# A change to a kernel

A Trainium2 kernel in raw Bass. Each change is traced through the code before it is run; then its result is given, and at the end why.

## The inputs

From the reference program:

~~~python
D_MODEL = 1024
BATCH = 1
SEQ = 512
DEPTH = 1
DEC_BATCH = 1
DEC_SEQ = 32
PAST_LEN = 256
CHUNK = 64
Q_BLOCK = 128
HEAD_DIM = 64
N_HEADS_A = 8
N_HEADS_B = 8
WIDTH_A = N_HEADS_A * HEAD_DIM
WIDTH_B = N_HEADS_B * HEAD_DIM
IDX_HEADS = 8
IDX_DIM = 64
TOPK_MAX = 256
ROPE_THETA = 500000.0
EPS = 1e-6
NEG_INF = -1e30
D_IN = 4 * WIDTH_A + IDX_HEADS * IDX_DIM + IDX_DIM + IDX_HEADS + 4 * WIDTH_B + 2 * D_MODEL
kernel_name = "dsa_stickbreaking_gated_hybrid_step"
_drawn_inputs = setup_inputs
def setup_inputs(seed: int = 0) -> dict:
    key = jax.random.key(seed)
    ks = jax.random.split(key, 16)
    nrm = lambda k, shape, scale: jax.random.normal(k, shape, jnp.float32) * scale
    return {
        "x_prompt": nrm(ks[0], (BATCH, SEQ, D_MODEL), 1.0),
        "x_sample": nrm(ks[1], (DEC_BATCH, DEC_SEQ, D_MODEL), 1.0),
        "cache_a_k": nrm(ks[2], (DEPTH, DEC_BATCH, PAST_LEN, N_HEADS_A, HEAD_DIM), 1.0),
        "cache_a_v": nrm(ks[3], (DEPTH, DEC_BATCH, PAST_LEN, N_HEADS_A, HEAD_DIM), 1.0),
        "cache_idx_k": nrm(ks[4], (DEPTH, DEC_BATCH, PAST_LEN, IDX_DIM), 1.0),
        "cache_b_k": nrm(ks[5], (DEPTH, DEC_BATCH, PAST_LEN, N_HEADS_B, HEAD_DIM), 1.0),
        "cache_b_v": nrm(ks[6], (DEPTH, DEC_BATCH, PAST_LEN, N_HEADS_B, HEAD_DIM), 1.0),
        "norm_g": 1.0 + nrm(ks[7], (DEPTH, D_MODEL), 0.02),
        "w_in": nrm(ks[8], (DEPTH, D_MODEL, D_IN), D_MODEL ** -0.5),
        "q_norm_g": 1.0 + nrm(ks[9], (DEPTH, HEAD_DIM), 0.02),
        "k_norm_g": 1.0 + nrm(ks[10], (DEPTH, HEAD_DIM), 0.02),
        "idx_k_norm_g": 1.0 + nrm(ks[11], (DEPTH, IDX_DIM), 0.02),
        "w_a_out": nrm(ks[12], (DEPTH, WIDTH_A, D_MODEL), WIDTH_A ** -0.5),
        "w_b_out": nrm(ks[13], (DEPTH, WIDTH_B, D_MODEL), WIDTH_B ** -0.5),
        "w_o": nrm(ks[14], (DEPTH, D_MODEL, D_MODEL), D_MODEL ** -0.5),
    }
def setup_inputs(seed=0):
    import zlib
    import numpy as np
    out = dict(_drawn_inputs(seed))
    spreads = {}
    factors = {'cache_b_k': 3.033, 'norm_g': 2.844, 'q_norm_g': 8.0, 'idx_k_norm_g': 2.759}
    for name, (base, spread) in spreads.items():
        noise = np.random.default_rng([zlib.crc32(name.encode()), seed]).standard_normal(out[name].shape)
        drawn = base * np.exp(spread * noise) if base else spread * noise
        out[name] = __import__('jax').numpy.asarray(drawn.astype(out[name].dtype))
    for name, factor in factors.items():
        out[name] = (out[name] * factor).astype(out[name].dtype)
    return out
~~~

## The kernel

This version passes the check below. Parts that the changes do not touch are left out, as marked.

~~~python
from contextlib import ExitStack
import numpy as np
import concourse.bass as bass
from concourse import mybir
F32 = mybir.dt.float32
F32R = mybir.dt.float32r
BF16 = mybir.dt.bfloat16
ALU = mybir.AluOpType
ACT = mybir.ActivationFunctionType
AX = mybir.AxisListType
P = 128
D = 1024
KC = D // P
SEQ, DEC, PAST = 512, 32, 256
NT = SEQ + DEC
HALF_NT = NT // 2
H, HD = 8, 64
PAIRS = H // 2
W = H * HD
# ... lines 20 to 30 left out
UC = 256
# ... lines 32 to 44 left out
PACK = 1280
KIND = {"vb": "tm", "ka": "tm", "qa": "tm", "va": "tm", "kb": "fm", "qb": "fm", "ub": "fm", "ua": "fm"}
COL = {"vb": VB, "kb": KB, "qb": QB, "ka": KA, "qa": QA, "va": VA, "ua": UA, "ub": UB}
UNITS = [(n, KIND[n[:2]]) for n in ("vb0", "vb1", "ka0", "ka1", "kb0", "kb1", "qb0", "qb1", "ub0", "qa0", "qa1", "ub1",
# ... lines 49 to 54 left out
FAST = [f"gate{d}" for d in range(3, D // P)]
# ... lines 56 to 58 left out
U = {name: i for i, (name, _) in enumerate(UNITS)}
GROUPS = []
# ... lines 61 to 68 left out
def groups_of(*names):
    return [g for n in names for g in range(FIRST_GROUP[U[n]], LAST_GROUP[U[n]] + 1)]
STEPS = [(p, blocks) for p in range(PAIRS) for blocks in ((3,), (2,), (1, 0))]
N_STEPS = len(STEPS) + 1
# ... lines 73 to 76 left out
B_SLOTS = 2 * (N_STEPS + 2)
B_FILL = groups_of("qb1", "ub0", "qa0", "qa1", "ub1", "ua0", "ua1")[:B_SLOTS]
POST_B = groups_of("va0")
A_FILL = groups_of("va1", "gate0", "gate1")
U_GROUPS = groups_of("ub0", "ub1", "ua0", "ua1")
assert DOT_FILL + PRE_B + B_FILL + POST_B + A_FILL == list(range(FIRST_GROUP[U["vb1"]] + 4, len(GROUPS)))
# ... lines 83 to 86 left out
TWOS = (N_STEPS + 1) // 2
def a_fill(d):
    return A_FILL[2 * d:2 * d + 2]
def steps_of(d):
    return [t for t in (2 * d, 2 * d + 1) if 0 <= t < N_STEPS]
# ... lines 92 to 102 left out
for _g in range(len(GROUPS)):
    if _g in DOT_FILL:
        BANK.append((6, 7, 4, 5)[DOT_FILL.index(_g) % 4])
    elif _g in PRE_B:
        BANK.append((6, 7, 2, 3)[PRE_B.index(_g) % 4])
    elif _g in B_FILL:
        BANK.append((7, 2, 3)[B_FILL.index(_g) % 3])
    elif _g in POST_B:
        BANK.append((7, 6)[POST_B.index(_g) % 2])
    elif _g in A_FILL:
        _k = A_FILL.index(_g)
# ... lines 114 to 126 left out
def raw_count(u):
    return 16 * (u // 2 + 1)
# ... lines 129 to 132 left out
def sample_units(name):
    return sum(UNITS[v][1] == "tm" for v in range(U[name] + 1))
def big_index(u):
    return sum(kind != "mix" for _, kind in UNITS[:u])
ITEMS = ([("iq", p) for p in range(PAIRS)] + [("ik", 0), ("is", 0)]
# ... lines 138 to 142 left out
ITEM_BANK = [n % 6 for n in range(len(ITEMS))]
# ... lines 144 to 149 left out
OUT_BANK = [4, 5, 6, 7, 0, 1, 2, 3]
FORMS = {"b11": 0, "t1": 1, "t3": 2, "t2": 3, "t4": 4, "b22": 5, "b21": 6}
QUAD = {"b11": 0, "b12": 1, "b22": 2, "b21": 3}
PARTS = [("b11",), ("t1", "t3"), ("t2", "t4"), ("b22", "b21")]
QUARTER = KC * UC // 4
SLOT = 7 * QUARTER
# ... lines 156 to 161 stand in the diff
def build(nc, x_kw_qi, cache_a_k, cache_a_v, cache_idx_k, cache_b_k, cache_b_v, q_norm_g, k_norm_g,
          idx_k_norm_g, rope_const, w_units, w_mixes,
          y_fm, new_a_k_p, new_a_v_p, new_idx_k_p, new_b_k_fm, new_b_v_p,
          new_a_k_s, new_a_v_s, new_idx_k_s, new_b_v_s):
    with ExitStack() as ctx:
        place = [(nc.sbuf_base + 63) // 64 * 64]
        def sb_at(name, cols, dt, at):
            return nc.alloc_sbuf_tensor_at(name, [P, cols], dt, offset=at)
        def sb(name, cols, dt=F32):
            at = place[0]
            place[0] += (4 * cols + 31) // 32 * 32
            return sb_at(name, cols, dt, at)
        def sem(name):
            return ctx.enter_context(nc.semaphore(name))
        def by(c, ap):
            return ap.rearrange("p (c n) -> p c n", c=c)
        xhi = by(KC, sb("xhi", KC * NT, F32R)[:, :])
        xlo = by(KC, sb("xlo", KC * NT, F32R)[:, :])
        raw = by(2, sb("raw", 2 * KC * UC)[:, :])
# ... lines 181 to 186 left out
        q_flat = sb("q_flat", H * NT)[:, :]
        qP = by(PAIRS, q_flat[:, 0:PAIRS * NT])
        at_k = place[0]
        kT = by(PAIRS, sb("kT", PAIRS * KEYS)[:, :])
        at_tm = place[0]
# ... lines 192 to 197 left out
        wk_flat = sb("wk", 5 * PACK)[:, :]
        wk = by(5, wk_flat)
# ... lines 200 to 204 left out
        bias = sb("bias", PACK)[:, :]
# ... lines 206 to 230 left out
        stages = [by(4, sb_at(f"stage{k}", 4 * CHUNK_COLS, F32, at)[:, :]) for k, at in enumerate((at_tm, at_wk))]
        fhi = by(KC, sb_at("fhi", KC * FIRST, F32R, at_v)[:, :])
        flo = by(KC, sb_at("flo", KC * FIRST, F32R, at_v + 4 * KC * FIRST)[:, :])
        assert at_v + 8 * KC * FIRST <= at_tm and 16 * CHUNK_COLS <= 16 * PACK
# ... lines 235 to 240 left out
        iq_flat = sb_at("iq_flat", H * NT, F32R, at_q)[:, :]
# ... lines 242 to 244 left out
        ikT = by(2, sb_at("ikT", 2 * KEYS, F32R, at_k)[:, :])
        relus = by(4, wk_flat[:, 0:4 * SEQ])
        sig = wk_flat[:, 0:2048].rearrange("p (d r n) -> p d r n", d=2, r=2)
        rest = wk_flat[:, 2048:4096].rearrange("p (d r n) -> p d r n", d=2, r=2)
        aT = wk_flat[:, 4096:6144].rearrange("p (d r n) -> p d r n", d=2, r=2)
        start_z = wk_flat[:, 6144:6400].bitcast(BF16)
        later = start_z[:, 3 * P:4 * P]
        prob = wk_flat[:, 0:2048].rearrange("p (d r n) -> p d r n", d=2, r=2)
        probT = wk_flat[:, 2048:4096].rearrange("p (d r n) -> p d r n", d=2, r=2)
        v_flat = sb_at("gates_v", 7 * W, F32, at_v)[:, :]
        gates = ([by(2, wk_flat[:, c:c + 2 * NT]) for c in (4096, 4096 + 2 * NT, 0, 2 * NT, 4 * NT)]
                 + [by(2, v_flat[:, c:c + 2 * NT]) for c in (0, 2 * NT, 4 * NT)])
        ohi_a = by(PAIRS, sb_at("ohi_a", PAIRS * NT, F32R, at_tm)[:, :])
        ohi_b = by(PAIRS, sb_at("ohi_b", PAIRS * NT, F32R, at_bias)[:, :])
        olo = by(2 * PAIRS, sb_at("olo", 2 * PAIRS * NT, F32R, at_o)[:, :])
        mhi, mlo = xhi, xlo
        res = by(KC, sb_at("res", KC * NT, F32, at_q)[:, :])
        half_x = KC // 2 * HALF_NT
        s_hi, s_lo = {}, {}
# ... lines 264 to 277 stand in the diff
        assert at_q + 8 * SLOT <= at_tm and at_whi + 8 * SLOT <= at_v
        PS = ctx.enter_context(nc.psum_tensor("PS", [P, 8 * 512], F32))
        ps = by(8, PS[:, :])
        flat = PS[:, :]
        x_in = [sem(f"x_in{c}") for c in range(KC)]
        f_in, x0_in, x_hi0 = sem("f_in"), sem("x0_in"), sem("x_hi0")
        raw_ready = [sem("raw_ready0"), sem("raw_ready1")]
        const_in, cache_i_in, cache_bk_in, cache_bv_in, cache_ak_in, cache_av_in, res_in = (
            sem(n) for n in ("const_in", "cache_i_in", "cache_bk_in", "cache_bv_in", "cache_ak_in", "cache_av_in",
                             "res_in"))
        w_hi, w_lo, const_ready = (sem(n) for n in ("w_hi", "w_lo", "const_ready"))
        x_sq, x_added, x_ss, x_mean, x_rs = (sem(n) for n in ("x_sq", "x_added", "x_ss", "x_mean", "x_rs"))
        x_hi, x_lo, f_hi, f_lo, x_st = (sem(n) for n in ("x_hi", "x_lo", "f_hi", "f_lo", "x_st"))
        f_hi0, chunk_done, xs_scaled, xn_hi, xn_lo = (
            sem(n) for n in ("f_hi0", "chunk_done", "xs_scaled", "xn_hi", "xn_lo"))
        kw_done, kw_raw_out, qi_done, qi_out, qi_rows = (
            sem(n) for n in ("kw_done", "kw_raw_out", "qi_done", "qi_out", "qi_rows"))
        r_wide_ready, rb_done, rb_out = (sem(n) for n in ("r_wide_ready", "rb_done", "rb_out"))
        sample_rows, group_done, group_act, group_dve = (
            sem(n) for n in ("sample_rows", "group_done", "group_act", "group_dve"))
        kw_tr, kw_out, ki_ss, ki_rs, i_rows = (sem(n) for n in ("kw_tr", "kw_out", "ki_ss", "ki_rs", "i_rows"))
        item_done, item_hi, item_lo, item_out = (sem(n) for n in ("item_done", "item_hi", "item_lo", "item_out"))
        dot_done, relu_done, acc_done = (sem(n) for n in ("dot_done", "relu_done", "acc_done"))
        topk_step, bias_done, bias_rep = (sem(n) for n in ("topk_step", "bias_done", "bias_rep"))
        k_rows, q_rows = sem("k_rows"), sem("q_rows")
        squared, summed_up, rooted, neg_done = (sem(n) for n in ("squared", "summed_up", "rooted", "neg_done"))
        z_begun, z_done, sig_done, scan_done, a_done, at_done, at_out, pv_done, pv_out = (
            sem(n) for n in ("z_begun", "z_done", "sig_done", "scan_done", "a_done", "at_done", "at_out", "pv_done", "pv_out"))
        lg_done, mx_done, e_done, p_done, pt_done, pt_out, av_done, av_out = (
            sem(n) for n in ("lg_done", "mx_done", "e_done", "p_done", "pt_done", "pt_out", "av_done", "av_out"))
# ... lines 308 to 315 stand in the diff
        st_ki, st_kb, st_vb, st_ka, st_va, st_y = (sem(n) for n in ("st_ki", "st_kb", "st_vb", "st_ka", "st_va", "st_y"))
        act_chain, dve_chain, pool_chain = sem("act_chain"), sem("dve_chain"), sem("pool_chain")
        def wview(buf, uu):
            return by(2 * EC if UNITS[uu][1] == "mix" else KC, buf[:, uu % 2, 0:unit_cols(uu)])
        def rows_p(ap):
            ap = ap.rearrange("a b s h d -> (a b s) (h d)") if len(ap.shape) == 5 else ap.rearrange("a b s d -> (a b s) d")
# ... lines 322 to 324 left out
        def halved(h):
            return slice(HALF_NT * h, HALF_NT * (h + 1))
# ... lines 327 to 334 left out
        def group_out_wait(eng, g):
            eng.wait_ge(group_act if ON_ACT[g] else group_dve, outs_by(ON_ACT[g], g))
# ... lines 337 to 340 left out
        def _(sp):
            def load_unit(name):
                uu = U[name]
                if uu >= 2 and UNITS[uu - 2][1] == "fast":
                    sp.wait_ge(f_lo_done, len(PARTS) * (fast_index(uu - 2) + 1))
                elif uu >= 2:
                    sp.wait_ge(w_lo, direct_index(uu - 2) + 1)
                src = w_mixes[int(name[3:])] if UNITS[uu][1] == "mix" else w_units[big_index(uu)]
                sp.dma_start(raw[:, uu % 2, 0:unit_cols(uu)], src).then_inc(raw_ready[uu % 2], 16)
# ... lines 350 to 372 left out
            group_out_wait(sp, LAST_GROUP[U["vb1"]])
# ... lines 374 to 381 left out
            group_out_wait(sp, LAST_GROUP[U["kb1"]])
# ... lines 383 to 386 left out
            sp.dma_start(rows_p(new_a_k_p), tm[:, 0:4, W:2 * W]).then_inc(st_ka, 16)
            sp.dma_start(rows_s(new_a_k_s), tm[0:DEC, 4, W:2 * W]).then_inc(st_ka, 16)
            for name in ("ua0", "ua1", "va0", "va1"):
                load_unit(name)
            sp.wait_ge(z_done, N_STEPS)
# ... lines 392 to 394 left out
            sp.wait_ge(pv_done, N_STEPS)
# ... lines 396 to 398 left out
            group_out_wait(sp, LAST_GROUP[U["va1"]])
            sp.dma_start(rows_p(new_a_v_p), vals[:, 0:4, :]).then_inc(st_va, 16)
            sp.dma_start(rows_s(new_a_v_s), vals[0:DEC, 6, :]).then_inc(st_va, 16)
# ... lines 402 to 404 left out
            for name, _ in UNITS[U["gate2"]:]:
                load_unit(name)
                if name == "mix2":
                    sp.wait_ge(f_done, len(PRODUCTS) * len(FAST))
                    sp.dma_start(res, x_kw_qi.rearrange("c p n -> p c n")[:, :, 1:FIRST_AT]).then_inc(res_in, 16)
            for g in range(2 * KC):
                e, h = divmod(g, 2)
                sp.wait_ge(y_out, g + 1)
                sp.dma_start(y_fm[:, e, halved(h)], res[:, e, halved(h)]).then_inc(st_y, 16)
# ... lines 414 to 418 left out
        def _(pe):
# ... lines 420 to 482 left out
            def group(g):
                uu, part = GROUPS[g]
# ... lines 485 to 488 left out
                if bank_before(g) is not None:
                    group_out_wait(pe, bank_before(g))
# ... lines 491 to 525 left out
            def item(n):
# ... lines 527 to 539 left out
                last.then_inc(item_done, 1)
# ... lines 541 to 559 left out
            def z(t):
# ... lines 561 to 565 left out
                if t < len(STEPS) and t % 3 == 0:
                    group_out_wait(pe, FIRST_GROUP[U[f"qb{t // 6}"]] + 2 * (t // 3 % 2) + 1)
# ... lines 568 to 632 left out
            for t in range(N_STEPS + 2):
# ... lines 634 to 636 left out
                if t >= 2:
                    if t == 2:
                        group_out_wait(pe, max(g for g in range(B_FILL[0]) if BANK[g] == 6))
                        pe.wait_ge(cache_bv_in, 16)
                        pe.wait_ge(sample_rows, sample_units("vb1"))
                        group_out_wait(pe, LAST_GROUP[U["vb1"]])
# ... lines 643 to 651 left out
            pe.wait_ge(sig_done, N_STEPS)
            pe.wait_ge(at_out, N_STEPS)
            for bank in (2, 3):
                group_out_wait(pe, max(g for g in B_FILL if BANK[g] == bank))
# ... lines 656 to 664 left out
            def logits(t):
                if t == 0:
                    pe.wait_ge(item_out, len(ITEMS) - len(I_ITEMS))
                if t >= 2:
                    pe.wait_ge(mx_done, t - 1)
# ... lines 670 to 688 left out
                last.then_inc(lg_done, 1)
# ... lines 690 to 702 left out
            def weigh_a(t):
                if t == 0:
                    group_out_wait(pe, LAST_GROUP[U["va0"]])
                    group_out_wait(pe, A_FILL[1])
                if t == 2 * 3:
                    group_out_wait(pe, LAST_GROUP[U["va1"]])
# ... lines 709 to 714 left out
            for d in range(TWOS):
                fill = a_fill(d)
                for t in steps_of(d):
                    if d >= 2 and t == 2 * d:
                        group_out_wait(pe, a_fill(d - 1)[1])
                    logits(t)
                for k in range(2):
                    if d >= 1:
                        turn(2 * d - 2 + k, prob, p_done, pt_out, pt_done)
                    if k == 1 and d >= 1:
                        pe.wait_ge(mx_done, 2 * d + 1)
# ... lines 726 to 742 left out
            def fast_gate(i):
                banks = FAST_BANKS[i % 2]
                for n, form, block_, b in PRODUCTS:
                    part = [form in p for p in PARTS].index(True)
                    pe.wait_ge(f_lo_done, len(PARTS) * i + part + 1)
# ... lines 748 to 752 left out
                    elif n == "p5":
                        if i == 0:
                            pe.wait_ge(s_low, 3)
# ... lines 756 to 763 left out
                    elif n == "p7":
                        pe.wait_ge(f_act, 4 * i + 3)
                        if i == 0:
                            pe.wait_ge(s3_low, 1)
                    elif n == "p2":
                        if i >= 2:
                            pe.wait_ge(f_dve, 3 * (i - 2) + 3)
                        else:
                            pe.wait_ge(pt_out, N_STEPS)
# ... lines 773 to 786 left out
            def mix(d):
                uu = U[f"mix{d}"]
                pe.wait_ge(w_lo, direct_index(uu) + 1)
                if d == 0:
                    pe.wait_ge(f_dve, 3 * len(FAST))
                elif d == 1:
                    pe.wait_ge(f_act, 4 * len(FAST))
# ... lines 794 to 819 left out
            pe.wait_ge(w_lo, direct_index(U["out0"]) + 1)
# ... lines 821 to 826 left out
            for g in range(3, 2 * KC):
                if g % 4 == 0:
                    pe.wait_ge(w_lo, direct_index(U[f"out{g // 4}"]) + 1)
# ... lines 830 to 833 left out
        def _(act):
            chain = [0]
            def link(ins):
                chain[0] += 1
                ins.then_inc(act_chain, 1)
                act.wait_ge(act_chain, chain[0])
            def w_high(name):
                uu = U[name]
                act.wait_ge(raw_ready[uu % 2], raw_count(uu))
                if uu >= 2:
# ... lines 844 to 847 left out
                    elif kind == "fast":
                        act.wait_ge(f_done, len(PRODUCTS) * (len(FAST) - 1))
# ... lines 850 to 854 left out
                act.activation(whi[:, uu % 2, 0:n], raw[:, uu % 2, 0:n], ACT.Copy).then_inc(w_hi, 1)
# ... lines 856 to 858 left out
            for c in range(KC):
                if c == 0:
                    act.wait_ge(x0_in, 16)
                    act.activation(xhi[:, 0, halved(0)], x_of(0)[:, halved(0)], ACT.Copy, scale=gain_of(0)).then_inc(x_hi0, 1)
# ... lines 863 to 866 left out
                if c == 0:
                    act.activation(xhi[:, 0, halved(1)], x_of(0)[:, halved(1)], ACT.Copy, scale=gain_of(0)).then_inc(x_hi, 1)
                else:
                    act.activation(xhi[:, c, :], x_of(c), ACT.Copy, scale=gain_of(c)).then_inc(x_hi, 1)
# ... lines 871 to 885 left out
            def normed_high(c):
# ... lines 887 to 891 left out
                act.activation(xhi[:, c, :], x_of(c), ACT.Copy).then_inc(xn_hi, 1)
# ... lines 893 to 896 left out
            for h in range(2):
                act.wait_ge(kw_done, h + 1)
                act.activation(kw_raw[:, halved(h)], ps[0:KW, 6 + h, 0:HALF_NT], ACT.Copy).then_inc(kw_raw_out, 1)
# ... lines 900 to 911 left out
            def evacuate(g):
                uu, part = GROUPS[g]
# ... lines 914 to 940 left out
            def sigmoid_u(g):
                k = U_GROUPS.index(g)
                act.wait_ge(group_done, g + 1)
                if k >= 1:
                    group_out_wait(act, U_GROUPS[k - 1])
# ... lines 946 to 949 left out
            def filled(g):
                if ON_ACT[g]:
                    evacuate(g)
                elif UNITS[GROUPS[g][0]][0][0] == "u":
                    sigmoid_u(g)
                unit_next(g)
# ... lines 956 to 958 left out
            for n in I_ITEMS:
                kind, p = ITEMS[n]
                act.wait_ge(item_done, n + 1)
# ... lines 962 to 987 left out
            def square_tile(t, c, k, name):
                n = TILES[t][1]
                group_out_wait(act, FIRST_GROUP[U[name]] + t)
# ... lines 991 to 995 left out
            for k, g in enumerate(PRE_B):
                filled(g)
# ... lines 998 to 1035 left out
            for t in range(N_STEPS + 2):
                mine = b_fill(t)
                if t < N_STEPS:
                    sigmoids(t)
                if t + 1 < N_STEPS:
                    begin_z(t + 1)
                filled(mine[0])
                query_squares(2 * t)
                if 1 <= t <= N_STEPS:
                    turned(t - 1, aT, at_done, pv_done, at_out)
                filled(mine[1])
                query_squares(2 * t + 1)
            def item(n):
                kind, p = ITEMS[n]
                act.wait_ge(item_done, n + 1)
# ... lines 1051 to 1055 left out
                elif kind == "ak":
                    ins = act.activation(kT[:, p, 0:SEQ], bank, ACT.Copy)
                elif kind == "qs":
# ... lines 1059 to 1062 left out
            filled(POST_B[0])
            for n in K_ITEMS:
                item(n)
            filled(POST_B[1])
# ... lines 1067 to 1069 left out
            for g in POST_B[2:-1]:
                filled(g)
            evacuate(POST_B[-1])
            def exps(t):
                act.wait_ge(mx_done, t + 1)
# ... lines 1075 to 1077 left out
                for r in range(2):
                    for i in step_blocks(t):
                        o, n = (0, SKEYS) if i == "s" else (BLOCK_COL[i], n_keys(i))
                        pr = prob[:, t % 2, r, o:o + n]
                        last = act.activation(pr, pr, ACT.Exp, bias=nmx[:, k:k + 1], accum_out=esum[:, k:k + 1])
                        k += 1
# ... lines 1084 to 1090 stand in the diff
            def high_a(c):
                if c == 0:
                    act.wait_ge(f_done, len(PRODUCTS) * (len(FAST) - 1) + AT["p7"])
# ... lines 1094 to 1099 stand in the diff
            act.wait_ge(st_ka, 32)
            def filled_a(d, k):
                for g in a_fill(d)[k:k + 1]:
                    if ON_ACT[g]:
                        evacuate(g)
            for d in range(TWOS):
                now, ago = steps_of(d), steps_of(d - 1)
                if ago:
                    turned(ago[0], probT, pt_done, av_done, pt_out)
                exps(now[0])
                if d == TWOS - 1:
                    act.activation(top[:, 0, 0:2], unity, ACT.Sigmoid)
                filled_a(d, 0)
                if ago:
                    turned(ago[1], probT, pt_done, av_done, pt_out)
                filled_a(d, 1)
                if len(now) == 2:
                    exps(now[1])
                if d == 0:
                    unit_next(POST_B[-1])
# ... lines 1120 to 1127 stand in the diff
                    act.wait_ge(raw_ready[uu % 2], raw_count(uu))
                    if i >= 2:
                        act.wait_ge(f_done, len(PRODUCTS) * (i - 1))
                    elif i == 1:
# ... lines 1132 to 1137 stand in the diff
                    src = raw[:, uu % 2, QUARTER * QUAD[first]:QUARTER * QUAD[first] + n]
                else:
                    act.wait_ge(t_done, 3 * i + (1 if first == "t1" else 3))
                    src = slots_t[i % 2][:, o:o + n]
                act.activation(slots_hi[i % 2][:, o:o + n], src, ACT.Copy).then_inc(f_hi_done, 1)
            turned(N_STEPS - 1, probT, pt_done, av_done, pt_out)
            fast_high(0, 0)
            act.wait_ge(pt_done, N_STEPS)
            act.wait_ge(gates_done, gates_counted(EARLY_GATES, 0))
            act.activation(by(2, gates[EARLY_GATES][:, 0, :]), ps[:, 0:2, 0:HALF_NT], ACT.Sigmoid).then_inc(gates_sig, 1)
            for part in range(1, len(PARTS)):
# ... lines 1149 to 1155 stand in the diff
                bank = ps[:, FAST_BANKS[i % 2]["b" if product == "p5" else "a"], 0:HALF_NT]
                act.activation(gates[EARLY_GATES + 1 + i][:, f, halved(h)], bank, ACT.Copy).then_inc(f_act, 1)
            def next_high(i, part):
                if i + 1 < len(FAST):
                    fast_high(i + 1, part)
                elif part in (1, 3):
                    w_high(f"mix{part // 2}")
            for i in range(len(FAST)):
# ... lines 1164 to 1172 left out
                if i == len(FAST) - 1:
# ... lines 1174 to 1176 left out
                if i < EARLY_GATES:
                    group_out_wait(act, LAST_GROUP[U[f"gate{i}"]])
# ... lines 1179 to 1190 left out
        def _(dve):
            chain = [0]
            def link(ins):
                chain[0] += 1
                ins.then_inc(dve_chain, 1)
                dve.wait_ge(dve_chain, chain[0])
            def w_low(name):
                uu = U[name]
                dve.wait_ge(w_hi, direct_index(uu) + 1)
                n = unit_cols(uu)
                dve.tensor_tensor(wlo[:, uu % 2, 0:n], raw[:, uu % 2, 0:n], whi[:, uu % 2, 0:n].bitcast(F32),
                                  ALU.subtract).then_inc(w_lo, 1)
            def x_low(c):
# ... lines 1204 to 1208 left out
                dve.scalar_tensor_tensor(xlo[:, c, :], x_of(c), gain_of(c), xhi[:, c, :].bitcast(F32),
                                         ALU.mult, ALU.subtract).then_inc(x_lo, 1)
# ... lines 1211 to 1214 left out
                dve.tensor_tensor(flo[:, c, :], first_of(c), fhi[:, c, :].bitcast(F32), ALU.subtract).then_inc(f_lo, 1)
            def x_sums(c):
# ... lines 1217 to 1219 left out
                else:
                    dve.wait_ge(x_added, c)
                    last = dve.tensor_tensor(x_sum[:, 0:NT], x_sum[:, 0:NT], x_square[:, c % 4, :], ALU.add)
                    if c < KC - 1:
                        last.then_inc(x_added, 1)
                    else:
                        link(last)
# ... lines 1227 to 1235 left out
            dve.tensor_scalar(xss[:, 0:4], ps[:, 5, 0:8:2], 1.0 / D, EPS, ALU.mult, ALU.add)
            dve.tensor_scalar(xss[0:2 * DEC, 4:5], ps[0:2 * DEC, 5, 8:9], 1.0 / D, EPS, ALU.mult, ALU.add).then_inc(x_mean, 1)
# ... lines 1238 to 1243 left out
            for c in range(KC):
# ... lines 1245 to 1247 left out
                dve.tensor_tensor(xlo[:, c, :], x_of(c), xhi[:, c, :].bitcast(F32), ALU.subtract).then_inc(xn_lo, 1)
# ... lines 1249 to 1303 left out
            dve.tensor_tensor(ikT[:, 1, SEQ:SEQ + PAST], past_i, ikT[:, 0, SEQ:SEQ + PAST].bitcast(F32),
                              ALU.subtract).then_inc(item_lo, 1)
# ... lines 1306 to 1308 left out
            def evacuate(g):
# ... lines 1310 to 1315 left out
                else:
                    dve.wait_ge(u_sig, U_GROUPS.index(g) + 1)
                    su = suA if name[1] == "a" else suB
                    ins = dve.tensor_tensor(su[:, 2 * int(name[2]) + f, halved(h)], bank, silu_tmp, ALU.mult)
                ins.then_inc(group_dve, 1)
            def filled(g):
                if not ON_ACT[g]:
                    evacuate(g)
# ... lines 1324 to 1365 left out
            for n, (h, b) in enumerate(DOTS):
                dve.wait_ge(relu_done, n + 1)
                if b == "s":
                    for k in range(4):
# ... lines 1370 to 1373 left out
                        else:
                            if k == 0:
                                dve.wait_ge(acc_done, n)
                            ins = dve.scalar_tensor_tensor(scores(b), r, w, scores(b), ALU.mult, ALU.add)
# ... lines 1378 to 1384 left out
                else:
                    dve.wait_ge(acc_done, n)
                    dve.scalar_tensor_tensor(scores(b), r, w, scores(b), ALU.mult, ALU.add).then_inc(acc_done, 1)
                if h == H - 1:
                    dve.wait_ge(acc_done, n + 1)
                    if b == 3:
                        link(dve.memset(scores(3)[0:CHUNK, n_keys(3) - CHUNK:n_keys(3)], NEG))
# ... lines 1392 to 1398 left out
            link(dve.memset(bias[:, QOFF[0]:QOFF[0] + P], 0.0))
            link(dve.memset(bias[0:CHUNK, QOFF[0] + CHUNK:QOFF[0] + P], NEG))
            def mean_squares(t, k):
# ... lines 1402 to 1405 left out
                link(dve.tensor_reduce(nss[0:n, t, :], squares[k % 2][0:n, :].rearrange("p (h d) -> p h d", h=H), AX.X, ALU.add))
                dve.tensor_scalar(nss[0:n, t, :], nss[0:n, t, :], 1.0 / HD, EPS, ALU.mult, ALU.add).then_inc(summed_up, 1)
            def half_heads(n, t0, t1, c, half):
                return heads(n, t0, t1, c + half * W // 2, 4)
            def norm_scale(c, half):
                for n, t0, t1 in ((P, 0, 4), (DEC, 4, 5)):
                    v = half_heads(n, t0, t1, c, half)
                    root = nrs[0:n, t0:t1, 4 * half:4 * half + 4].unsqueeze(3).to_broadcast([n, t1 - t0, 4, HD])
                    last = dve.tensor_tensor(v, v, root, ALU.mult)
                link(last)
            def norm_gain(c, half, a):
                for n, t0, t1 in ((P, 0, 4), (DEC, 4, 5)):
                    v = half_heads(n, t0, t1, c, half)
                    gain = gk[0:n, a, :].unsqueeze(1).unsqueeze(1).to_broadcast([n, t1 - t0, 4, HD])
                    last = dve.tensor_tensor(v, v, gain, ALU.mult)
                link(last)
# ... lines 1422 to 1427 left out
            for k, g in enumerate(PRE_B):
# ... lines 1429 to 1433 left out
                elif k < K_SCALE + 2:
                    dve.wait_ge(rooted, 5)
                    norm_scale(W, k - K_SCALE)
                elif k < K_SCALE + 4:
# ... lines 1438 to 1448 left out
            def weighed(n, done, out, c0, su):
                dve.wait_ge(done, 3 * n + 3 if n < PAIRS else N_STEPS)
                group_out_wait(dve, U_GROUPS[(0 if c0 else 2 * PAIRS) + (2 * n + 2 if n < PAIRS else 2 * PAIRS) - 1])
                if n < PAIRS:
                    ins = dve.tensor_tensor(oT[:, c0 + n, 0:SEQ], ps[:, 6, :], su[:, n, 0:SEQ], ALU.mult)
                else:
                    ins = dve.tensor_tensor(oT[:, c0:c0 + PAIRS, SEQ:NT], by(PAIRS, ps[:, 6, 0:PAIRS * DEC]),
                                            su[:, :, SEQ:NT], ALU.mult)
                ins.then_inc(out, 1)
            def query_norms(slot):
                if slot == 0:
                    rotate_tiles(W, False)
                    dve.sem_inc(k_rows, 1)
# ... lines 1462 to 1470 left out
                if slot == Q_ROTATE + 5:
                    rotate_tiles(0, False)
                    dve.sem_inc(q_rows, 1)
            for t in range(N_STEPS + 2):
# ... lines 1475 to 1477 left out
                if t < N_STEPS:
                    scan(t)
                for k in range(2):
                    fill(mine[k])
                    if rounds_done != ROUNDS:
                        topk_half()
                        if rounds_done == ROUNDS:
# ... lines 1485 to 1492 stand in the diff
                    dve.wait_ge(pt_done, t - 1)
                if t == len(STEPS):
                    dve.wait_ge(bias_rep, 64)
                bank, k = 2 * (t % 2), 4 * (t % 2)
                for r in range(2):
                    for i in step_blocks(t):
                        if i == "s":
                            o, n, mask = 0, SKEYS, bias_r
                        else:
                            o, n, mask = BLOCK_COL[i], n_keys(i), bias[:, QOFF[i]:QOFF[i] + n_keys(i)]
                        last = dve.tensor_tensor_reduce(prob[:, t % 2, r, o:o + n], ps[:, bank + r, o:o + n], mask, 1.0, -3e38,
                                                        ALU.add, ALU.max, mx[:, k:k + 1])
                        k += 1
                link(last)
                k0 = 4 * (t % 2)
                dve.tensor_scalar(nmx[:, k0:k], mx[:, k0:k], -1.0, None, ALU.mult).then_inc(mx_done, 1)
            def normed(t):
# ... lines 1510 to 1512 left out
                link(dve.reciprocal(rsum[:, k:k + 2 * len(blocks)], esum[:, k:k + 2 * len(blocks)]))
# ... lines 1514 to 1516 left out
                        pr = prob[:, t % 2, r, o:o + n]
                        last = dve.tensor_scalar(pr, pr, rsum[:, k:k + 1], None, ALU.mult)
                        k += 1
                last.then_inc(p_done, 1)
            def o_low(c):
# ... lines 1522 to 1532 stand in the diff
                    for g in a_fill(d - 1):
                        unit_next(g)
                normed(now[0])
                for g in fill_d[0:1]:
                    filled(g)
                if len(now) == 2:
                    masked(now[1])
                if d >= 1 and ends_pair(2 * d - 2):
                    weighed((2 * d - 2) // 3, av_done, av_out, 0, suA)
                for g in fill_d[1:2]:
# ... lines 1543 to 1548 stand in the diff
                if part == 1:
                    dve.wait_ge(t_done, 3 * i + 2)
                uu, first = U[FAST[i]], PARTS[part][0]
                o, n = QUARTER * FORMS[first], QUARTER * len(PARTS[part])
                lo, hi = slots_lo[i % 2][:, o:o + n], slots_hi[i % 2][:, o:o + n].bitcast(F32)
                if first in QUAD:
                    src = raw[:, uu % 2, QUARTER * QUAD[first]:QUARTER * QUAD[first] + n]
                else:
# ... lines 1557 to 1562 stand in the diff
            dve.wait_ge(s3_high, 1)
            dve.tensor_tensor(s_lo["s3"], s3_sum, s_hi["s3"].bitcast(F32), ALU.subtract).then_inc(s3_low, 1)
            def added(i, product, copied, f, h):
                dve.wait_ge(f_act, 4 * i + copied)
                dve.wait_ge(f_done, len(PRODUCTS) * i + AT[product])
                bank = ps[:, FAST_BANKS[i % 2][{"p3": "b", "p7": "a", "p2": "c"}[product]], 0:HALF_NT]
                v = gates[EARLY_GATES + 1 + i][:, f, halved(h)]
                dve.tensor_tensor(v, v, bank, ALU.add).then_inc(f_dve, 1)
            def next_low(i, part):
                if i + 1 < len(FAST):
                    fast_low(i + 1, part)
                elif part in (1, 3):
                    w_low(f"mix{part // 2}")
            for i in range(len(FAST)):
# ... lines 1577 to 1587 left out
            for d in range(D // P):
# ... lines 1589 to 1598 left out
                dve.tensor_tensor(gates[d][:, 0, :], gates[d][:, 0, :], gates[d][:, 1, :], ALU.add).then_inc(mixed, 1)
                dve.wait_ge(m_hi, d + 1)
                dve.tensor_tensor(mlo[:, d, :], gates[d][:, 0, :], mhi[:, d, :].bitcast(F32), ALU.subtract).then_inc(m_lo, 1)
                w_low(f"mix{d + 2}" if d + 2 < D // P else f"out{d + 2 - D // P}")
            dve.wait_ge(res_in, 16)
            for g in range(2 * KC):
                e, h = divmod(g, 2)
                dve.wait_ge(y_done, g + 1)
                v = res[:, e, halved(h)]
                dve.tensor_tensor(v, v, ps[:, OUT_BANK[g % 8], 0:HALF_NT], ALU.add).then_inc(y_out, 1)
# ... lines 1609 to 1611 left out
        def _(pool):
            chain = [0]
            def link(ins):
                chain[0] += 1
                ins.then_inc(pool_chain, 1)
                pool.wait_ge(pool_chain, chain[0])
# ... lines 1618 to 1624 left out
            def inverse_root(out, sums, cols):
                link(pool.tensor_scalar(sums, sums, 1.0 / HD, EPS, ALU.mult, ALU.add))
                return pool.tensor_tensor(out, sums, halves[0:sums.shape[0], 0:cols], ALU.pow)
            for c in range(KC):
                pool.wait_ge(x_lo, c + 1)
                pool.tensor_copy(xst[:, c, 0:DEC], xhi[:, c, SEQ:NT].bitcast(F32))
                pool.tensor_copy(xst[:, c, DEC:2 * DEC], xlo[:, c, SEQ:NT].bitcast(F32)).then_inc(x_st, 1)
            pool.wait_ge(const_in, 64)
            pool.tensor_scalar(gk[:, 0, :], gk[:, 0, :], HD ** -0.5, 0.0, ALU.mult, ALU.add).then_inc(const_ready, 1)
# ... lines 1634 to 1636 left out
            pool.tensor_copy(xst[:, :, 0:DEC], xhi[:, :, SEQ:NT].bitcast(F32))
            pool.tensor_copy(xst[:, :, DEC:2 * DEC], xlo[:, :, SEQ:NT].bitcast(F32)).then_inc(x_st, 1)
# ... lines 1639 to 1641 left out
            pool.tensor_tensor(tm[0:DEC, 4, 0:W], tm[0:DEC, 4, 0:W], qi_low, ALU.add).then_inc(qi_rows, 1)
            link(pool.tensor_copy(ident_b, ident))
            pool.memset(later_s, NEG)
            pool.memset(start_z[:, 0:3 * P], 0.0)
            link(pool.memset(later, NEG))
            for p in range(PAIRS):
                v = later_s[DEC * p:DEC * p + DEC, :]
                link(pool.affine_select(v, v, [[1, DEC]], ALU.is_ge, 0.0, base=0, channel_multiplier=-1))
            pool.affine_select(later, later, [[1, P]], ALU.is_ge, 0.0, base=0, channel_multiplier=-1).then_inc(const_ready, 1)
            def add_sample(name):
                group_out_wait(pool, LAST_GROUP[U[name]])
# ... lines 1653 to 1658 left out
                pool.tensor_tensor(dst, dst, low_part[0:DEC, :], ALU.add).then_inc(sample_rows, 1)
# ... lines 1660 to 1666 left out
            def filled(g):
                name = UNITS[GROUPS[g][0]][0]
                if UNITS[GROUPS[g][0]][1] == "tm" and g == LAST_GROUP[U[name]]:
                    add_sample(name)
# ... lines 1671 to 1675 left out
            for g in DOT_FILL:
                filled(g)
            for k, g in enumerate(PRE_B):
                filled(g)
                if K_SQUARE + 2 <= k < K_SQUARE + 7:
                    roots(k - K_SQUARE - 2)
            for t in range(N_STEPS + 2):
                mine = b_fill(t)
                if t < N_STEPS:
                    weights(t)
                for k in range(2):
# ... lines 1687 to 1725 stand in the diff
                both = slots_t[i % 2][:, QUARTER * FORMS["t1"]:QUARTER * (FORMS["t1"] + 2)]
                pool.tensor_tensor(both, raw[:, uu % 2, QUARTER:3 * QUARTER], raw[:, uu % 2, 0:2 * QUARTER],
                                   ALU.subtract).then_inc(t_done, 1)
                pool.wait_ge(t_done, 3 * i + 1)
# ... lines 1730 to 1741 stand in the diff
        "idx_k_norm_g", "rope_const", "w_units", "w_mixes"]
_OUTS = [(P, KC, NT),
         (1, 1, SEQ, H, HD), (1, 1, SEQ, H, HD), (1, 1, SEQ, HD), (P, PAIRS, NT), (1, 1, SEQ, H, HD),
         (1, 1, DEC, H, HD), (1, 1, DEC, H, HD), (1, 1, DEC, HD), (1, 1, DEC, H, HD)]
def rope_tables():
    half = HR
# ... lines 1748 to 1758 left out
def laid_out(inputs):
# ... lines 1760 to 1764 left out
    for name, kind in UNITS:
# ... lines 1766 to 1768 left out
        elif kind == "fast":
# ... lines 1770 to 1772 left out
        elif kind == "gate":
            c = P * int(name[4:])
            units.append(by_partition(np.concatenate([w_in[:, GA + c:GA + c + P], w_in[:, GB + c:GB + c + P]], axis=1)))
        elif kind == "out":
# ... lines 1777 to 1787 left out
def kernel(**inputs):
# ... lines 1789 to 1802 left out
    for i, shape in enumerate(_OUTS):
# ... lines 1804 to 1813 left out
~~~

## The check

Each version is built for the chip and then run in the instruction-level simulator with its race detector on. The run must end, and the outputs must be finite and agree with the reference within bounds. A version can fail by a data race, a semaphore race, a deadlock, NaN or inf, wrong values, a read of memory that it has not written, or a refusal by the build. The simulator fills memory that was never written with NaN and refuses most reads of bytes that still belong to an earlier tile.

## Change 1, to the kernel above

~~~diff
--- before.py
+++ after.py
@@ -156,6 +156,7 @@
 PRODUCTS = [("p1", "b11", "x11", "a"), ("p5", "t1", "s1", "b"), ("p6", "t2", "s2", "a"), ("p3", "b22", "s4", "b"),
             ("p7", "t3", "s3", "a"), ("p2", "b21", "x12", "c"), ("p4", "t4", "x22", "a")]
 AT = {n: k + 1 for k, (n, _, _, _) in enumerate(PRODUCTS)}
+SUM_STEPS = (0, 1, 3)
 FAST_BANKS = [{"a": 0, "b": 2, "c": 4}, {"a": 1, "b": 3, "c": 5}]
 def n_keys(b):
     return SKEYS if b == "s" else P * (b + 1)
@@ -264,14 +265,15 @@
         for k, n in enumerate(("s1", "s2", "s4")):
             s_hi[n] = by(KC // 2, sb_at(f"{n}_hi", half_x, F32R, at_tm + 8 * k * half_x)[:, :])
             s_lo[n] = by(KC // 2, sb_at(f"{n}_lo", half_x, F32R, at_tm + 8 * k * half_x + 4 * half_x)[:, :])
-        s_sum = {n: by(KC // 2, sb_at(f"{n}_sum", half_x, F32, at_tm + 8 * k * half_x + 4 * half_x)[:, :])
-                 for k, n in enumerate(("s1", "s2", "s4"))}
-        high_sum = by(KC // 2, sb_at("high_sum", half_x, F32, at_tm)[:, :])
+        s_sum = {n: by(KC // 2, v) for n, v in (("s1", wk_flat[:, 4096:4096 + half_x]),
+                                                ("s2", wk_flat[:, 4096 + half_x:4096 + 2 * half_x]),
+                                                ("s4", q_flat[:, PAIRS * NT:PAIRS * NT + half_x]),
+                                                ("s3", q_flat[:, PAIRS * NT + half_x:PAIRS * NT + 2 * half_x]))}
         assert at_tm + 24 * half_x <= at_wk
         for n, c, h in (("x11", 0, 0), ("x12", 4, 0), ("s3", 0, 1), ("x22", 4, 1)):
             s_hi[n] = xhi[:, c:c + KC // 2, HALF_NT * h:HALF_NT * (h + 1)]
             s_lo[n] = xlo[:, c:c + KC // 2, HALF_NT * h:HALF_NT * (h + 1)]
-        s3_sum = by(KC // 2, v_flat[:, 4 * NT:4 * NT + half_x])
+        s3_sum = by(KC // 2, bias[:, 0:half_x])
         slots_hi = [sb_at(f"slot_hi{k}", SLOT, F32R, at)[:, :] for k, at in enumerate((at_q, at_whi))]
         slots_lo = [sb_at(f"slot_lo{k}", SLOT, F32R, at + 4 * SLOT)[:, :] for k, at in enumerate((at_q, at_whi))]
         slots_t = [sb_at(f"slot_t{k}", SLOT, F32, at + 4 * SLOT)[:, :] for k, at in enumerate((at_q, at_whi))]
@@ -308,8 +310,8 @@
         u_sig, o_hi, o_lo, q_turned = (sem(n) for n in ("u_sig", "o_hi", "o_lo", "q_turned"))
         gates_done, gates_sig, mix_done, mix_used, mixed, m_hi, m_lo = (
             sem(n) for n in ("gates_done", "gates_sig", "mix_done", "mix_used", "mixed", "m_hi", "m_lo"))
-        s_summed, s_high, s_low, s3_summed, s3_high, s3_low = (
-            sem(n) for n in ("s_summed", "s_high", "s_low", "s3_summed", "s3_high", "s3_low"))
+        s_summed, s_high, s_low, s3_moved, s3_high, s3_low = (
+            sem(n) for n in ("s_summed", "s_high", "s_low", "s3_moved", "s3_high", "s3_low"))
         t_done, f_hi_done, f_lo_done, f_done, f_act, f_dve, f_sig = (
             sem(n) for n in ("t_done", "f_hi_done", "f_lo_done", "f_done", "f_act", "f_dve", "f_sig"))
         y_done, y_out = sem("y_done"), sem("y_out")
@@ -1084,7 +1086,7 @@
                 last.then_inc(e_done, 1)
             def high_b(c):
                 if c == 0:
-                    act.wait_ge(mx_done, N_STEPS)
+                    act.wait_ge(s3_low, 1)
                     act.wait_ge(sample_rows, sample_units("va1"))
                 act.wait_ge(pv_out, 5)
                 act.activation(ohi_b[:, c, :], oT[:, PAIRS + c, :], ACT.Copy).then_inc(o_hi, 1)
@@ -1094,6 +1096,9 @@
                 act.wait_ge(av_out, PAIRS + 1)
                 act.activation(ohi_a[:, c, :], oT[:, c, :], ACT.Copy).then_inc(o_hi, 1)
             def sum_high(k):
+                if k == 0:
+                    act.wait_ge(item_done, len(ITEMS))
+                    group_out_wait(act, U_GROUPS[-1])
                 act.wait_ge(s_summed, k + 1)
                 n = ("s1", "s2", "s4")[k]
                 act.activation(s_hi[n], s_sum[n], ACT.Copy).then_inc(s_high, 1)
@@ -1120,8 +1125,8 @@
                 for g in a_fill(d):
                     if g != A_FILL[-1]:
                         unit_next(g)
-                if d in (3, 4, 5):
-                    sum_high(d - 3)
+                if d in SUM_STEPS:
+                    sum_high(SUM_STEPS.index(d))
             def fast_high(i, part):
                 uu = U[FAST[i]]
                 if part == 0:
@@ -1132,6 +1137,8 @@
                         act.wait_ge(gates_done, gates_counted(EARLY_GATES, 1))
                     else:
                         act.wait_ge(lg_done, N_STEPS)
+                        act.wait_ge(s3_moved, 1)
+                        act.wait_ge(s_low, 3)
                 first = PARTS[part][0]
                 o, n = QUARTER * FORMS[first], QUARTER * len(PARTS[part])
                 if first in QUAD:
@@ -1149,7 +1156,7 @@
                 fast_high(0, part)
             act.wait_ge(gates_done, gates_counted(EARLY_GATES, 1))
             act.activation(by(2, gates[EARLY_GATES][:, 1, :]), ps[:, 2:4, 0:HALF_NT], ACT.Sigmoid).then_inc(gates_sig, 1)
-            act.wait_ge(s3_summed, 1)
+            act.wait_ge(s3_moved, 1)
             act.activation(s_hi["s3"], s3_sum, ACT.Copy).then_inc(s3_high, 1)
             def taken(i, product, f, h):
                 act.wait_ge(f_done, len(PRODUCTS) * i + AT[product])
@@ -1485,8 +1492,36 @@
                             topk_end()
                     query_norms(2 * t + k)
             weighed(PAIRS, pv_done, pv_out, PAIRS, suB)
-            for g in POST_B:
+            def x_part(n, part):
+                c, h = {"11": (0, 0), "12": (4, 0), "21": (0, 1), "22": (4, 1)}[n]
+                return (xhi, xlo)[part][:, c:c + KC // 2, halved(h)].bitcast(F32)
+            def sum_x(out, a, b, op):
+                link(dve.tensor_tensor(out, a, b, op))
+            def x_sums_of(n):
+                v = s_sum[n]
+                if n == "s1":
+                    sum_x(v, x_part("21", 0), x_part("22", 0), ALU.add)
+                    sum_x(v, v, x_part("21", 1), ALU.add)
+                    sum_x(v, v, x_part("22", 1), ALU.add)
+                elif n == "s2":
+                    sum_x(v, s_sum["s1"], x_part("11", 0), ALU.subtract)
+                    sum_x(v, v, x_part("11", 1), ALU.subtract)
+                elif n == "s4":
+                    sum_x(v, x_part("12", 0), s_sum["s2"], ALU.subtract)
+                    sum_x(v, v, x_part("12", 1), ALU.add)
+                else:
+                    sum_x(v, x_part("11", 0), x_part("21", 0), ALU.subtract)
+                    sum_x(v, v, x_part("11", 1), ALU.add)
+                    sum_x(v, v, x_part("21", 1), ALU.subtract)
+                dve.sem_inc(s_summed, 1)
+            for k, g in enumerate(POST_B):
                 fill(g)
+                if k >= 1:
+                    x_sums_of(("s1", "s2", "s4", "s3")[k - 1])
+            def sum_low(k):
+                dve.wait_ge(s_high, k + 1)
+                n = ("s1", "s2", "s4")[k]
+                dve.tensor_tensor(s_lo[n], s_sum[n], s_hi[n].bitcast(F32), ALU.subtract).then_inc(s_low, 1)
             def masked(t):
                 dve.wait_ge(lg_done, t + 1)
                 if t >= 2:
@@ -1522,11 +1557,30 @@
                 dve.wait_ge(o_hi, c + 1)
                 n, hi = (PAIRS + c, ohi_b[:, c, :]) if c < PAIRS else (c - PAIRS, ohi_a[:, c - PAIRS, :])
                 dve.tensor_tensor(olo[:, n, :], oT[:, n, :], hi.bitcast(F32), ALU.subtract).then_inc(o_lo, 1)
+            def third_moved():
+                dve.wait_ge(mx_done, N_STEPS)
+                dve.tensor_copy(s3_sum, s_sum["s3"]).then_inc(s3_moved, 1)
+            def first_sums():
+                uu = U[FAST[0]]
+                dve.wait_ge(raw_ready[uu % 2], raw_count(uu))
+                dve.wait_ge(lg_done, N_STEPS)
+                dve.wait_ge(s3_moved, 1)
+                q = [raw[:, uu % 2, QUARTER * k:QUARTER * (k + 1)] for k in range(4)]
+                t = {n: slots_t[0][:, QUARTER * FORMS[n]:QUARTER * (FORMS[n] + 1)] for n in ("t1", "t2", "t4")}
+                both = slots_t[0][:, QUARTER * FORMS["t1"]:QUARTER * (FORMS["t1"] + 2)]
+                dve.tensor_tensor(both, raw[:, uu % 2, QUARTER:3 * QUARTER], raw[:, uu % 2, 0:2 * QUARTER],
+                                  ALU.subtract).then_inc(t_done, 1)
+                dve.wait_ge(t_done, 1)
+                dve.tensor_tensor(t["t2"], q[QUAD["b22"]], t["t1"], ALU.subtract).then_inc(t_done, 1)
+                dve.wait_ge(t_done, 2)
+                dve.tensor_tensor(t["t4"], q[QUAD["b21"]], t["t2"], ALU.subtract).then_inc(t_done, 1)
             for d in range(TWOS):
                 now, fill_d = steps_of(d), a_fill(d)
                 if d >= 2 and ends_pair(2 * d - 3):
                     weighed((2 * d - 3) // 3, av_done, av_out, 0, suA)
                 masked(now[0])
+                if d == TWOS - 1:
+                    third_moved()
                 if d == 1:
                     unit_next(POST_B[-1])
                 if d >= 1:
@@ -1543,6 +1597,8 @@
                     filled(g)
                 if len(now) == 2:
                     normed(now[1])
+                if d in SUM_STEPS:
+                    sum_low(SUM_STEPS.index(d))
             weighed(PAIRS - 1, av_done, av_out, 0, suA)
             def fast_low(i, part):
                 dve.wait_ge(f_hi_done, len(PARTS) * i + part + 1)
@@ -1557,6 +1613,7 @@
                     src = slots_t[i % 2][:, o:o + n]
                 dve.tensor_tensor(lo, src, hi, ALU.subtract).then_inc(f_lo_done, 1)
             fast_low(0, 0)
+            first_sums()
             weighed(PAIRS, av_done, av_out, 0, suA)
             for part in range(1, len(PARTS)):
                 fast_low(0, part)
@@ -1687,39 +1744,15 @@
                     filled(mine[k])
                     if Q_SQUARE + 2 <= 2 * t + k < Q_SQUARE + 7:
                         roots(2 * t + k - Q_SQUARE + 3)
-            for g in POST_B:
+            for g in POST_B + A_FILL[:5]:
                 filled(g)
-            def sums(out, a, b, op):
-                return pool.tensor_tensor(out, a, b, op)
-            def x_part(n, part):
-                c, h = {"11": (0, 0), "12": (4, 0), "21": (0, 1), "22": (4, 1)}[n]
-                return (xhi, xlo)[part][:, c:c + KC // 2, halved(h)].bitcast(F32)
-            pool.wait_ge(item_done, len(ITEMS))
-            pool.wait_ge(st_ka, 32)
-            group_out_wait(pool, U_GROUPS[-1])
-            sums(high_sum, x_part("21", 0), x_part("22", 0), ALU.add)
-            link(sums(s_sum["s1"], x_part("21", 1), x_part("22", 1), ALU.add))
-            link(sums(s_sum["s1"], s_sum["s1"], high_sum, ALU.add))
-            link(sums(s_sum["s2"], s_sum["s1"], x_part("11", 0), ALU.subtract))
-            pool.sem_inc(s_summed, 1)
-            for g in A_FILL[:5]:
-                filled(g)
-            link(sums(s_sum["s2"], s_sum["s2"], x_part("11", 1), ALU.subtract))
-            link(sums(s_sum["s4"], x_part("12", 0), s_sum["s2"], ALU.subtract))
-            pool.sem_inc(s_summed, 1)
-            sums(s_sum["s4"], s_sum["s4"], x_part("12", 1), ALU.add).then_inc(s_summed, 1)
-            for k, n in enumerate(("s1", "s2", "s4")):
-                pool.wait_ge(s_high, k + 1)
-                sums(s_lo[n], s_sum[n], s_hi[n].bitcast(F32), ALU.subtract).then_inc(s_low, 1)
             def weight_sums(i):
                 uu = U[FAST[i]]
                 pool.wait_ge(raw_ready[uu % 2], raw_count(uu))
                 if i >= 2:
                     pool.wait_ge(f_done, len(PRODUCTS) * (i - 1))
-                elif i == 1:
+                else:
                     pool.wait_ge(gates_done, gates_counted(EARLY_GATES, 1))
-                else:
-                    pool.wait_ge(lg_done, N_STEPS)
                 q = [raw[:, uu % 2, QUARTER * k:QUARTER * (k + 1)] for k in range(4)]
                 t = {n: slots_t[i % 2][:, QUARTER * FORMS[n]:QUARTER * (FORMS[n] + 1)]
                      for n in ("t1", "t2", "t3", "t4")}
@@ -1730,12 +1763,6 @@
                 pool.tensor_tensor(t["t2"], q[QUAD["b22"]], t["t1"], ALU.subtract).then_inc(t_done, 1)
                 pool.wait_ge(t_done, 3 * i + 2)
                 pool.tensor_tensor(t["t4"], q[QUAD["b21"]], t["t2"], ALU.subtract).then_inc(t_done, 1)
-            weight_sums(0)
-            pool.wait_ge(av_done, N_STEPS)
-            pool.wait_ge(st_va, 32)
-            link(sums(s3_sum, x_part("11", 0), x_part("21", 0), ALU.subtract))
-            link(sums(s3_sum, s3_sum, x_part("11", 1), ALU.add))
-            sums(s3_sum, s3_sum, x_part("21", 1), ALU.subtract).then_inc(s3_summed, 1)
             for i in range(1, len(FAST)):
                 weight_sums(i)
 _INS = ["x_kw_qi", "cache_a_k", "cache_a_v", "cache_idx_k", "cache_b_k", "cache_b_v", "q_norm_g", "k_norm_g",
~~~

### Trace

1. Hunks in order.
- `SUM_STEPS = (0, 1, 3)` is new.
- `s_sum` moves: s1 and s2 to `wk_flat`, s4 and s3 to the upper half of `q_flat`. `s3_sum` moves to `bias[:, 0:half_x]` and `high_sum` goes.
- `s3_summed` becomes `s3_moved`.
- `high_b` waits on `s3_low`.
- `sum_high` gains item and U-group waits, and runs at d = 0, 1, 3.
- `fast_high(0, 0)` gains waits on `s3_moved` and `s_low`.
- ACT waits on `s3_moved` before `s3_high`.
- DVE takes over `x_sums_of`, `sum_low`, `third_moved` and `first_sums` (the i = 0 weight sums).
- Pool loses all x sums and `weight_sums(0)`, and keeps i = 1 to 4.

2. Sizes. half_x = 4·272 = 1088 and NT = 544. s1 is wk 4096..5184 and s2 is wk 5184..6272. s4 is q 2176..3264 and s3 is q 3264..4352, which ends exactly at H·NT = 4352. `bias` has 1280 columns, so 1088 fit. STEPS has 12 entries, so N_STEPS = 13 and TWOS = 7.

3. Do s1 and s2 land on live `aT` (4096..6144) or `start_z` (6144..6400)? DVE first runs `weighed(PAIRS, pv_done, ...)`, which waits for `pv_done` 13. By then PE has done every read of `aT`, and the z matmuls that used `start_z` came earlier on PE. `prob` and `probT` stop at 4096. The write is safe.

4. gates[0] is exactly s1's range and gates[1] exactly s2's. The five sum slots against POST_B make a tm unit five groups. A_FILL is then va1 (5), gate0 (4), gate1 (4), so gate0's first group comes at d = 2 and gate1's at d = 4. s1 is last read by `sum_low(0)` at d = 0. An ACT evacuation at d = 2 follows `exps(4)`, which waits for `mx_done` 5, a DVE increment issued after that read. A DVE evacuation follows `sum_low(0)`, which waited for `s_high` 1, and the `link` wait in `masked(2)` lies between the two. s2 is read at d = 1. The step choice protects both.

5. Arithmetic. s1 = x21 + x22, high and low parts. s2 = s1 − x11. s4 = x12 − s2 in all parts. s3 = x11 − x21. These are the removed Pool formulas, and each dependent op goes through `link`, so the VectorE warning about a same-engine read-after-write is met. Each trailing `sem_inc(s_summed)` comes after a wait for completion.

6. The s_hi and s_lo buffers in `tm` are now written from d = 0. Before its loop ACT has `wait_ge(st_ka, 32)`, and `sum_high(0)` waits for all items and for the last U group, the same three conditions the Pool block had. `sum_low(k)` follows `s_high`. Could low sample rows of va1 sit in `tm`? `high_b` waits for `sample_rows` of va1 before writing from `at_bias`, which hints that they lie there. The address itself is left out.

7. s4 and s3 in upper `q_flat`. `iq_flat` was consumed by the dots, whose results DVE has already accumulated. Any other tenant and the target of the `cache_ak` load are in omitted lines, so this remains a moderate unknown. Later overlap: slot_hi0 is q 0..3584 and slot_lo0/slot_t0 start at 3584. `fast_high(0, 0)` waits for `lg_done` 13, `s3_moved` and `s_low` 3, and `first_sums` waits for `lg_done` and `s3_moved`. Those overwrites are held.

8. s3 into `bias`. `third_moved` comes after `masked(12)` and waits for `mx_done` 13, so no mask read remains. `masked(12)` also had `bias_rep` 64. ohi_b overwrites `bias`, and `high_b` now waits for `s3_low`. Does that wait deadlock? The printed ACT lines up to `s3_high` contain no `high_b` call. DVE reaches `s3_low` after `fast_low(0, 3)`, which ACT has fed by then. No cycle shows.

9. d-loop waits. At d = 0 ACT needs `mx_done` 2 before `sum_high(0)`, and DVE gives it before `sum_low(0)`. At d = 3 ACT needs `mx_done` 8, given before `sum_low(2)`. No cycle. `fast_low(0, 0)` needs only `f_hi_done` 1, whose source is raw, so `first_sums` behind it is reached.

10. `t_done` now has two writers. DVE in `first_sums` increments it three times, with `dve.wait_ge(t_done, 1)` and `dve.wait_ge(t_done, 2)` between. Pool in `weight_sums(1)` increments it three more times and waits for `3 * i + 1` = 4 and 5. ACT waits for 1 and 3 at i = 0, and DVE's `fast_low(0, 1)` waits for 2. All thresholds assume that DVE's three come first. Formerly one engine issued all of them in order.

11. Is Pool's first increment ordered after DVE's third? Pool has `pool.wait_ge(raw_ready[uu % 2], raw_count(uu))` for gate4 and `pool.wait_ge(gates_done, gates_counted(EARLY_GATES, 1))`. The gate4 load waits for `w_lo` of gate2, which DVE produces in `unit_next` in or around the d loop, before `first_sums`. `gates_done` comes from PE finishing gate2 in banks 0 to 3. Those banks last held logits, whose DVE reader finished at `mx_done` 13, also before `first_sums`. No printed wait makes gate2 depend on `t_done`, on `f_lo_done` 2 or on the final `av_out`. The gate2 lines of PE are left out, so a hidden wait cannot be excluded.

12. A concrete schedule. DVE sits in `fast_low(0, 0)`, waiting for ACT's first high copy, while PE runs gate2 to its end. Pool passes both waits and increments `t_done` to 1 with gate4's t1/t3. ACT's wait for 1 in `fast_high(0, 1)` is then met although slot_t0 has no t1. DVE's `wait_ge(t_done, 1)` can likewise pass on Pool's increment before its own t1 has landed. In practice DVE's few 512- to 1024-column ops probably beat PE's gate2 work, so values may still come out right. That is timing, and no semaphore enforces it.

13. Other places. Removing `weight_sums(0)` leaves the `else` branch serving i = 1 only, with the `gates_done` wait slot 1 needs. Pool's fills for POST_B and A_FILL[:5] remain, so `add_sample("va1")` still runs. Operands are SBUF tensors on DVE at partition 0, and all are legal. In `first_sums`, `both` writes forms 1 and 2 (t1, t3), and t2 and t4 follow as Pool did.

14. Weighing. Buffer moves and deadlock questions mostly close. The firm finding is `t_done`, incremented by DVE and Pool without an order while waits at 1, 2 and 3 can be met by either. The detector should report that as a semaphore race even when the timing is benign. Second is an unseen tenant of upper `q_flat`, which would give a data race. The forecast is a semaphore race on `t_done`.

Verdict before the run: it fails with a semaphore race (chance of passing: 27 in 100).

### Result

The version failed with a semaphore race.

~~~text
SemaphoreRace: Pool (I-6810) increments semaphore 205:t_done from 3 to 4 and is not ordered after DVE (I-6437)'s wait for it >= 1, which can be met by DVE (I-6435) (incremented it to 1) and also by this update: on hardware the wait may pass after either.
~~~

## Trying a fix

Trace steps 10 to 12 found this: DVE I-6437 waits for 1 after I-6435, and Pool I-6810 makes 3 to 4, unordered. Pool must wait for DVE's three increments. The dropped `st_va` wait also ordered later writes over likely `vals`; ACT regains it.

~~~diff
--- before.py
+++ after.py
@@ -1158,4 +1158,5 @@
             act.activation(by(2, gates[EARLY_GATES][:, 1, :]), ps[:, 2:4, 0:HALF_NT], ACT.Sigmoid).then_inc(gates_sig, 1)
             act.wait_ge(s3_moved, 1)
+            act.wait_ge(st_va, 32)
             act.activation(s_hi["s3"], s3_sum, ACT.Copy).then_inc(s3_high, 1)
             def taken(i, product, f, h):
@@ -1754,4 +1755,5 @@
                 else:
                     pool.wait_ge(gates_done, gates_counted(EARLY_GATES, 1))
+                    pool.wait_ge(t_done, 3)
                 q = [raw[:, uu % 2, QUARTER * k:QUARTER * (k + 1)] for k in range(4)]
                 t = {n: slots_t[i % 2][:, QUARTER * FORMS[n]:QUARTER * (FORMS[n] + 1)]
~~~

Every wait for 1, 2 or 3 now counts DVE increments, and Pool's first comes after all three, which suffices for a count wait. `first_sums` needs nothing from `weight_sums(1)`, so no cycle appears. SP issues both `st_va` stores before it loads gate2, so ACT's wait for 32 can be met. The remaining risk is a later race among the moved buffers that the first message hid; the printed waits cover those seen, so passing is likely. Chance of passing: 83 in 100.

The patched version passed the check.

The pass confirms that holding Pool's first `t_done` increment behind DVE's third cures the race; the patched version was not run on a chip. Given up is the overlap of Pool's i = 1 sums with `first_sums`. ACT's `st_va` wait guessed at left-out lines: no message asked for it, so its need is unproven and it may add more order than needed.

## Why change 1 failed

A wait for a count must not be satisfiable by an update ordered neither after the wait nor after the increments that it counted; the message reports such an update. Before the change Pool issued `weight_sums(0)` ahead of `weight_sums(1)`, so one engine's program order protected the counts.

A chip would be exposed too: the skill's overview calls the engines independent processors that synchronise only through semaphores.

The trace in hindsight. The forecast was right, and steps 10 to 12 decided it.

Step 4 is false in its "five sum slots": `if k >= 1` with four names gives four slots, k = 1 to 4, and it is these that imply five groups in POST_B.

Steps 6 and 7 rested partly on left-out lines (where va1's low rows lie, who else uses upper `q_flat`), and step 11 on PE's unprinted gate2 lines. The message settles step 11's doubt: no hidden wait ordered Pool. The pass clears, in the simulator, the suspicion about upper `q_flat` that step 7 raised and step 14 ranked second, since the patched version leaves that placement unchanged.

No step followed up the removal of Pool's `st_va` wait.

To carry over. When the first round of a counted semaphore moves to another engine while later rounds stay behind, check, for each wait of the first round, that the old engine's first increment is ordered after that wait or after the increments that the wait counted. Waiting for the new engine's last increment, as here, is enough for all of them; other gates that the old engine passes supply the order only where they depend on those waits or increments.
